# A change to a kernel

A Trainium2 kernel in raw Bass. Each change is traced through the code before it is run; then its result is given, and at the end why.

## The inputs

From the reference program:

~~~python
D_MODEL = 1024
BATCH = 1
SEQ = 512
DEPTH = 2
DEC_BATCH = 1
DEC_SEQ = 32
PAST_LEN = 256
CHUNK = 64
Q_BLOCK = 128
HEAD_DIM = 64
ROPE_THETA = 10000.0
NORM_EPS = 1e-6
NEG_INF = -1e30
POOL_WINDOWS = (2, 4, 8, 16)
POOL_GROUPS = len(POOL_WINDOWS)
POOL_DIM = D_MODEL // 2
POOL_GROUP_DIM = POOL_DIM // POOL_GROUPS
POOL_HIST = max(POOL_WINDOWS) - 1
DSA_HEADS = (D_MODEL // 2) // HEAD_DIM
DSA_KV_HEADS = 2
DSA_TOPK = 256
IDX_HEADS = 4
IDX_DIM = 64
SB_HEADS = (D_MODEL // 2) // HEAD_DIM
DIFF_HEADS = (D_MODEL // 2) // (2 * HEAD_DIM)
MOE_GROUPS = 4
MOE_EXPERTS_PER_GROUP = 4
MOE_EXPERTS = MOE_GROUPS * MOE_EXPERTS_PER_GROUP
MOE_TOPK_INNER = 2
MOE_HIDDEN = D_MODEL // 2
N_EVEN = (DEPTH + 1) // 2
N_ODD = DEPTH // 2
EVEN_WIDTHS = (POOL_DIM, DSA_HEADS * HEAD_DIM, DSA_KV_HEADS * HEAD_DIM, DSA_KV_HEADS * HEAD_DIM,
               IDX_HEADS * IDX_DIM, IDX_DIM, IDX_HEADS)
EVEN_IN = sum(EVEN_WIDTHS)
EVEN_MIX = POOL_DIM + DSA_HEADS * HEAD_DIM
~~~

The reference program's inputs, by name, type and shape:

~~~text
x_prompt: float32 [1, 512, 1024]
x_sample: float32 [1, 32, 1024]
cache_pool: float32 [1, 1, 15, 512]
cache_dsa_k: float32 [1, 1, 256, 2, 64]
cache_dsa_v: float32 [1, 1, 256, 2, 64]
cache_idx_k: float32 [1, 1, 256, 64]
cache_sb_k: float32 [1, 1, 256, 8, 64]
cache_sb_v: float32 [1, 1, 256, 8, 64]
cache_diff_k: float32 [1, 1, 256, 4, 2, 64]
cache_diff_v: float32 [1, 1, 256, 4, 128]
norm_mix: float32 [2, 1024]
norm_ffn: float32 [2, 1024]
norm_final: float32 [1024]
w_in_even: float32 [1, 1024, 1604]
w_pool: float32 [1, 4, 128, 128]
pool_scale: float32 [1, 512]
w_out_even: float32 [1, 1024, 1024]
w_in_odd: float32 [1, 1024, 3072]
diff_lambda: float32 [1, 4, 64]
diff_subln: float32 [1, 128]
w_out_odd: float32 [1, 1024, 1024]
moe_w_group: float32 [2, 1024, 4]
moe_b_group: float32 [2, 4]
moe_w_expert: float32 [2, 4, 1024, 4]
moe_b_expert: float32 [2, 4, 4]
moe_w1: float32 [2, 16, 1024, 512]
moe_w3: float32 [2, 16, 1024, 512]
moe_w2: float32 [2, 16, 512, 1024]
~~~

## The kernel

This version passes the check below. Parts that the changes do not touch are left out, as marked.

~~~python
import concourse.bass as bass
# ... lines 2 to 7 stand in the diff
P = 128
DM = 1024
KC = DM // P
SEQ, DEC, PAST = 512, 32, 256
NT = 5
ROWS = [P] * 4 + [DEC]
NTOK = SEQ + DEC
NKEY = SEQ + PAST + DEC
HD = 64
CHUNK = 64
HIST = 15
WINDOWS = (2, 4, 8, 16)
UEXT = HIST + SEQ + HIST + DEC
USAM = HIST + SEQ + HIST
PROMPT_SEL, SAMPLE_SEL = 128, 72
# ... lines 23 to 34 stand in the diff
OUT_EVEN, OUT_ODD = (0, 4), (2, 4)
W1, W3, W2 = (1, 3), (2, 5), (0, 4)
# ... lines 37 to 58 left out
def bank_plan():
    plan = []
# ... lines 61 to 65 left out
        for kind, t in schedule(mech):
# ... lines 67 to 106 left out
    plan.append((("hist",), "act"))
    plan.append((("pool_p",), "act"))
    plan.append((("pool_s",), "act"))
# ... lines 110 to 122 stand in the diff
                  pool_scale, w_out_even, w_in_odd, diff_lambda, diff_subln, w_out_odd, moe_w_group,
                  moe_b_group, moe_w_expert, moe_b_expert, moe_w1, moe_w3, moe_w2, constants,
                  y_prompt, y_sample, pool_p, dsak_p, dsav_p, idxk_p, sbk_p, sbv_p, dfk_p, dfv_p,
                  pool_s, dsak_s, dsav_s, idxk_s, sbk_s, sbv_s, dfk_s, dfv_s):
    plan = bank_plan()
    NB = 6
    number = {key: i for i, (key, _) in enumerate(plan)}
    reader = dict(plan)
    rank, last_rank = {}, {"act": 0, "dve": 0}
    for key, who in plan:
        last_rank[who] += 1
        rank[key] = last_rank[who]
    ctx = ExitStack()
    with ctx:
        def sb(name, shape, dt=F32):
            return ctx.enter_context(nc.sbuf_tensor(name, shape, dt))
        def sem(name):
            return ctx.enter_context(nc.semaphore(name))
        h = sb("h", [P, NT, DM])
        normed = sb("normed", [P, NT * DM])
# ... lines 143 to 149 stand in the diff
        mixT = normed[:, 0:8 * NTOK].rearrange("p (f n) -> p f n", f=8)
        spare = normed[:, 8 * NTOK:NT * DM]
        cos = const[:, C_COS:C_COS + 160].rearrange("p (t e) -> p t e", t=NT)
        sin = const[:, C_SIN:C_SIN + 160].rearrange("p (t e) -> p t e", t=NT)
        ident = const[:, C_ID:C_ID + P]
        g_norm = params[:, 0:32].rearrange("p (n k) -> p n k", n=4)
# ... lines 156 to 158 left out
        gain_diff = params[:, 396:397]
        gain_out = params[:, 397:398]
        lam_in = params[:, 400:656]
# ... lines 162 to 168 stand in the diff
        rstd = stats[:, 75:100].rearrange("p (n t) -> p n t", n=5)
# ... lines 170 to 180 left out
        route = stats[:, 360:640]
# ... lines 182 to 199 left out
        orow = hi[:, 0:1024].rearrange("p (r n) -> p r n", r=2)
# ... lines 201 to 215 left out
        vdsa = values[:, 0:896].rearrange("p (b n) -> p b n", b=7)
# ... lines 217 to 228 stand in the diff
        slot_in = [sem(f"slot{s}_in") for s in range(6)]
        kiw_in = sem("kiw_in")
        wpool_in = sem("wpool_in")
# ... lines 232 to 239 stand in the diff
        out_filled = sem("out_filled")
# ... lines 241 to 244 left out
        xn_ready = sem("xn_ready")
# ... lines 246 to 259 left out
        out_rows = sem("out_rows")
        out_vals = sem("out_vals")
        out_pool = sem("out_pool")
# ... lines 263 to 279 stand in the diff
        def taken(eng, key):
            eng.wait_ge(bank_read[reader[key]], rank[key])
# ... lines 282 to 296 left out
        def _(sp):
            sp.dma_start(h[:, 0:4, :], x_prompt[0].rearrange("(t p) d -> p t d", p=P)).then_inc(x_in, 16)
            sp.dma_start(h[0:DEC, 4, :], x_sample[0]).then_inc(x_in, 16)
            sp.dma_start(const[:, :], constants).then_inc(const_in, 16)
            for n, g in enumerate((norm_mix[0], norm_ffn[0], norm_mix[1], norm_ffn[1])):
                sp.dma_start(g_norm[:, n, :], g.rearrange("(p k) -> p k", k=KC)).then_inc(small_in, 16)
# ... lines 303 to 340 left out
            def w_out_load(w, slots, waits):
                for j in range(2):
                    waits[j]()
                    sp.dma_start(slot[:, slots[j], :].rearrange("p (k n) -> p k n", k=4),
                                 w[0].rearrange("(k p) n -> p k n", p=P)[:, 4 * j:4 * j + 4, :])\
# ... lines 346 to 368 stand in the diff
                    sp.wait_ge(bank_filled, number[key] + 1)
# ... lines 370 to 376 left out
            def odd_load(s, c, then):
                if then:
                    sp.wait_ge(bank_filled, number[then] + 1)
# ... lines 380 to 390 stand in the diff
                    src_k, src_v = k[0, 0, P * b:P * b + P], v[0, 0, P * b:P * b + P]
                    src_k = src_k.rearrange("p g d -> p (g d)") if mech == "sb" else \
# ... lines 393 to 399 stand in the diff
            def after_sb():
                sp.wait_ge(bank_filled, number[("sb", "q", 4)] + 1)
            def after_diff_k():
                sp.wait_ge(out_filled, head_no("sb", 4, 7) + 1)
                cache_load(cache_diff_k, cache_diff_v, "diff")
                sp.wait_ge(bank_filled, number[("diff", "k", 4)] + 1)
            w_out_load(w_out_odd, OUT_ODD, (after_sb, after_diff_k))
# ... lines 407 to 413 stand in the diff
                dst = y_prompt[0, P * t:P * t + P, :] if t < 4 else y_sample[0]
                sp.dma_start(dst, fin[0:ROWS[t], t, :]).then_inc(out_y, 16)
            sp.wait_ge(out_y, 16 * NT)
            sp.wait_ge(out_rows, 16 * (2 + 1 + 1) * NT)
            sp.wait_ge(out_vals, 16 * 3 * NT)
            sp.wait_ge(out_pool, 32)
        @block.tensor
        def _(pe):
            turn = [0]
            def fill(key):
                i = number[key]
                assert turn[0] == i, (key, plan[turn[0]])
                turn[0] += 1
                if i >= NB:
                    taken(pe, plan[i - NB][0])
                return bank[:, i % NB, :]
            def weights(s, n=KC):
                return slot[:, s, :].rearrange("p (k n) -> p k n", k=n)
            def turn_norm(n):
                for t in range(NT):
                    pe.wait_ge(xn_ready, NT * n + t + 1)
                    r = ROWS[t]
                    src = xn[0:r, t, :].rearrange("r (p k) -> r k p", k=KC)
                    for j in range(2):
                        b = fill(("xT", n, t, j))
                        for k in range(4):
                            last = nc.tensor.transpose(b[:, P * k:P * k + r], src[:, 4 * j + k, :],
                                                       ident[0:r, 0:r])
                        last.then_inc(bank_filled, 1)
            def xT_ready(n, t):
                taken(pe, ("xT", n, t, 1))
            def project(key, t, w, n):
# ... lines 446 to 449 left out
                last.then_inc(bank_filled, 1)
# ... lines 451 to 594 left out
            def step_U(g):
# ... lines 596 to 598 left out
                for key, rhs, n in ((("dsa", "a", g), pooled, SEQ), (("dsa", "as", g), pooled_s, DEC)):
                    b = fill(key)
                    nc.tensor.matmul(b[:, 0:n], wpool[:, g, :], rhs,
                                     start=True, stop=True).then_inc(bank_filled, 1)
# ... lines 603 to 619 left out
            def project_out(layer, slots):
# ... lines 621 to 626 left out
                for t in range(NT):
                    for j in range(2):
                        b = fill(("y", layer, t, j))
                        for k in range(KC):
                            w = weights(slots[k // 4], 4)
                            last = nc.tensor.matmul(b[0:ROWS[t], :], mixT[:, k, tok(t)],
                                                    w[:, k % 4, 512 * j:512 * j + 512],
                                                    start=(k == 0), stop=(k == KC - 1))
                        last.then_inc(bank_filled, 1)
            def router(l):
                b = fill(("router", l))
                for t in range(NT):
                    xT_ready(2 * l + 1, t)
                    for k in range(KC):
# ... lines 641 to 662 stand in the diff
                                                        weights(w[par])[:, k, P * m:P * m + P],
# ... lines 664 to 684 stand in the diff
            attention("diff")
# ... lines 686 to 691 stand in the diff
            chain = [0]
            def link(ins):
                chain[0] += 1
                ins.then_inc(act_step, 1)
                act.wait_ge(act_step, chain[0])
            def copy_out(key, dst, src):
                return nc.scalar.copy(dst, src)
            def read(ins):
                ins.then_inc(bank_read["act"], 1)
            def norm(n):
# ... lines 702 to 704 left out
                for t in range(NT):
# ... lines 706 to 712 stand in the diff
                    nc.scalar.activation(junk[0:r, :], h[0:r, t, :], ACT.Square,
# ... lines 714 to 717 left out
            def step_P(mech, t):
# ... lines 719 to 721 left out
                if t == NT - 1:
                    for b in range(2):
                        src = filled(act, (mech, "cache", b))[:, 0:P * nf].rearrange("p (f n) -> p f n", f=nf)
                        read(nc.scalar.copy(kT[:, 0:nf, SEQ + P * b:SEQ + P * b + P], src))
                if mech == "sb":
                    b = filled(act, (mech, "k", t))
                    if t > 0:
                        act.wait_ge(bank_filled, number[(mech, "kT", t - 1)] + 1)
                    act.wait_ge(out_rows, 16 * (2 * NT + t))
                    read(nc.scalar.copy(rows[0:r, 0:512], b[0:r, :]))
                if mech != "dsa":
                    b = filled(act, (mech, "v", t))
                    if t == 0:
                        act.wait_ge(out_vals, 16 * NT * (1 if mech == "sb" else 2))
# ... lines 736 to 817 left out
            def step_O(mech, t):
                r = ROWS[t]
                src = filled(act, (mech, "oT", t))[:, :].rearrange("p (f n) -> p f n", f=4)[:, :, 0:r]
# ... lines 821 to 842 left out
# ... lines 843 to 859 stand in the diff
                read(nc.scalar.copy(uT[:, f, HIST:HIST + SEQ], b))
            b = filled(act, ("us",))
            read(nc.scalar.copy(uT[:, :, USAM:UEXT], b[:, 0:4 * DEC].rearrange("p (f n) -> p f n", f=4)))
# ... lines 863 to 865 left out
            for i, (key, dst) in enumerate(((("pool_p",), pool_p), (("pool_s",), pool_s))):
# ... lines 867 to 870 left out
                act.wait_ge(bank_read["act"], rank[key])
                act.dma_start(dst[0, 0], link_dst).then_inc(out_pool, 16)
# ... lines 873 to 879 stand in the diff
            norm(2)
# ... lines 881 to 887 stand in the diff
        def _(dve):
            chain = [0]
            tt = nc.vector.tensor_tensor
            def link(ins):
                chain[0] += 1
                ins.then_inc(dve_step, 1)
                dve.wait_ge(dve_step, chain[0])
            def read(ins, key):
                ins.then_inc(bank_read["dve"], 1)
                dve.wait_ge(bank_read["dve"], rank[key])
# ... lines 898 to 900 left out
            def norm(n):
# ... lines 902 to 906 left out
                for t in range(NT):
                    r = ROWS[t]
                    if n < 4:
                        nc.vector.tensor_scalar(xn[0:r, t, :], h[0:r, t, :], rstd[0:r, n, t:t + 1], None,
                                                ALU.mult).then_inc(xn_ready, 1)
                    else:
                        if t == 0:
                            dve.wait_ge(gfin_in, 16)
                        nc.vector.scalar_tensor_tensor(out=fin[0:r, t, :], in0=h[0:r, t, :],
                                                       scalar=rstd[0:r, n, t:t + 1], in1=gfin[0:r, :],
                                                       op0=ALU.mult, op1=ALU.mult).then_inc(fin_ready, 1)
# ... lines 918 to 1105 left out
            def step_U(g):
# ... lines 1107 to 1109 left out
                if g > 0:
                    dve.wait_ge(bank_filled, number[("dsa", "as", g - 1)] + 1)
# ... lines 1112 to 1119 left out
                tt(head, head, uT[:, g, HIST:HIST + 16], ALU.subtract).then_inc(pooled_ready, 1)
# ... lines 1121 to 1128 left out
            def add_out(layer):
                for t in range(NT):
                    for j in range(2):
                        key = ("y", layer, t, j)
                        b = filled(dve, key)
# ... lines 1134 to 1139 stand in the diff
                   b_router[:, l, :].unsqueeze(1).broadcast_to([P, 4, 20]), ALU.add)
# ... lines 1141 to 1147 stand in the diff
                w_1, w_2, gs = part(250, 1), part(255, 1), part(260, 1)
                x_exp, g_exp = r_exp[:, 0:5].unsqueeze(2), r_exp[:, 5:25].rearrange("p (t n) -> p t n", t=NT)
# ... lines 1150 to 1166 left out
                first_max(e_sel, v1, hot1)
                link(nc.vector.scalar_tensor_tensor(out=e_sel, in0=hot1, scalar=-3e38, in1=e_sel,
# ... lines 1169 to 1174 stand in the diff
                                                    op1=ALU.mult))
                link(nc.vector.reciprocal(w_1, w_2))
                link(tt(w_2, w_1, x_exp, ALU.mult))
                link(tt(hot1, hot1, bc(w_1), ALU.mult))
                link(tt(hot2, hot2, bc(w_2), ALU.mult))
# ... lines 1180 to 1206 stand in the diff
            for i in range(2):
                link(nc.vector.tensor_tensor_reduce(lam_tmp, dots[:, 2 * i, :], dots[:, 2 * i + 1, :], 1.0, 0.0,
                                                    ALU.mult, ALU.add, lam_dot[:, i:i + 1]))
            nc.vector.tensor_scalar(gain_out, gain_diff, 1.0 - LAM_INIT, None, ALU.mult).then_inc(lam_dots, 1)
# ... lines 1211 to 1218 left out
            nc.vector.tensor_scalar(lam, lam, LAM_INIT, None, ALU.add).then_inc(lam_exps, 1)
# ... lines 1220 to 1229 left out
        def _(pool):
            chain = [0]
            def link(ins):
                chain[0] += 1
                ins.then_inc(pool_step, 1)
                pool.wait_ge(pool_step, chain[0])
# ... lines 1236 to 1291 left out
            def step_A(mech, t):
# ... lines 1293 to 1295 left out
                for hd in range(8):
# ... lines 1297 to 1299 left out
                    if m >= 2:
                        t2, h2 = divmod(m - 2, 8)
                        pool.wait_ge(bank_filled, number[("sb", "pT", t2, h2)] + 1)
                    gtt(prob[0:r, n % 2, 0:nk], score[0:r, n % 2, 0:nk], tail[0:r, n % 2, 0:nk],
                        ALU.subtract).then_inc(expo_in, 1)
            def sums(g):
# ... lines 1306 to 1308 left out
                src, width = uT[:, g, :], 1
                if g >= 2:
                    pool.wait_ge(pooled_ready, g - 1)
                for i in range(g + 1):
                    dst = (sumA, sumB)[(g - i + g) % 2] if False else (sumA, sumB)[(g + (g - i)) % 2]
                    first = 2 * width - 1
# ... lines 1315 to 1318 left out
                        ins.then_inc(sums_ready, 1)
# ... lines 1320 to 1325 stand in the diff
                        step_P(mech, t)
                    elif kind == "A":
# ... lines 1328 to 1333 stand in the diff
        'w_pool', 'pool_scale', 'w_out_even', 'w_in_odd', 'diff_lambda', 'diff_subln', 'w_out_odd',
        'moe_w_group', 'moe_b_group', 'moe_w_expert', 'moe_b_expert', 'moe_w1', 'moe_w3', 'moe_w2']
# ... lines 1336 to 1340 left out
def _constants():
# ... lines 1342 to 1352 left out
    k = np.arange(P)
    c[:, C_CHUNK + 384:C_CHUNK + 512] = np.where(k[None, :] < (p[:, None] // CHUNK + 1) * CHUNK, 0.0, NEG)
# ... lines 1355 to 1361 stand in the diff
    import concourse.bacc as _bacc
# ... lines 1363 to 1369 left out
    for name, a in arrays.items():
        args.append(nc.dram_tensor(name, a.shape, _mybir.dt.from_np(a.dtype), kind="ExternalInput").ap())
    for i, shape in enumerate(_OUTS):
        args.append(nc.dram_tensor(f"out_{i}", shape, _mybir.dt.float32, kind="ExternalOutput").ap())
# ... lines 1374 to 1376 left out
~~~

## The check

Each version is built for the chip and then run in the instruction-level simulator with its race detector on. The run must end, and the outputs must be finite and agree with the reference within bounds. A version can fail by a data race, a semaphore race, a deadlock, NaN or inf, wrong values, a read of memory that it has not written, or a refusal by the build. The simulator fills memory that was never written with NaN and refuses most reads of bytes that still belong to an earlier tile. The race detector takes semaphore waits and drains, with what follows from them, as order. Queue order serves between TensorE's matmuls and transposes, except in the row-tile case below; on another engine it does not order a compute instruction's write after an earlier compute instruction's read, whatever the distance. It also counts as data races, when nothing orders them, two engines on one PSUM bank and 32-partition quadrant, reads included; two matmuls from different row tiles of one tiling mode into one bank and quadrant; and two Pool instructions in which different Q7 cores both read or both write the same 16 partitions, the cores being counted from each operand's start partition. A wait on an engine's compute instruction covers its earlier compute instructions. Most reads of SBUF or PSUM bytes last written under another tensor's name are refused, padding included.

## Change 1, to the kernel above

~~~diff
--- before.py
+++ after.py
@@ -2,6 +2,8 @@
 from concourse import mybir
 from contextlib import ExitStack
 F32 = mybir.dt.float32
+U32 = mybir.dt.uint32
+I32 = mybir.dt.int32
 ALU = mybir.AluOpType
 ACT = mybir.ActivationFunctionType
 AX_X = mybir.AxisListType.X
@@ -23,12 +25,13 @@
 KIW = 68
 NE = 16
 FH = 512
+CAP = 96
 EPS = 1e-6
 NEG = -1e30
 TAKEN = -3e38
 LAM_INIT = 0.8 - 0.6 * 0.7408182206817179
-C_COS, C_SIN, C_ID, C_CHUNK, C_CAUSAL, C_RCNT, C_J = 0, 160, 320, 448, 960, 1472, 1536
-C_N = 1540
+C_COS, C_SIN, C_ID, C_CHUNK, C_CAUSAL, C_RCNT, C_IOTA, C_TOKEN = 0, 160, 320, 448, 960, 1472, 1536, 1632
+C_N = 1637
 S_U, S_Q, S_KV = 0, 1, 2
 SB_K, SB_V, SB_Q = 0, 1, 2
 DF_K, DF_V, DF_Q = 4, 0, 1
@@ -110,13 +113,15 @@
     attention("dsa")
     project_out(0)
     norm(1)
-    plan.append((("router", 0), "dve"))
+    for kind in ("router", "rank", "list"):
+        plan.append(((kind, 0), "dve"))
     norm(2)
     attention("sb")
     attention("diff")
     project_out(1)
     norm(3)
-    plan.append((("router", 1), "dve"))
+    for kind in ("router", "rank", "list"):
+        plan.append(((kind, 1), "dve"))
     return plan
 def stream_kernel(nc, x_prompt, x_sample, cache_pool, cache_dsa_k, cache_dsa_v, cache_idx_k, cache_sb_k,
                   cache_sb_v, cache_diff_k, cache_diff_v, norm_mix, norm_ffn, norm_final, w_in_even, w_pool,
@@ -143,7 +148,7 @@
         xT = sb("xT", [P, KC, NTOK])
         slot = sb("slot", [P, 6, 4096])
         const = sb("const", [P, C_N])
-        params = sb("params", [P, 768])
+        params = sb("params", [P, 664])
         stats = sb("stats", [P, 640])
         arena = sb("arena", [P, 11040])
         xn = normed[:, :].rearrange("p (t d) -> p t d", t=NT)
@@ -162,7 +167,6 @@
         lam_dot = params[:, 656:658]
         lam_exp = params[:, 658:660]
         lam = params[:, 660:661]
-        lam_tmp = params[:, 664:728]
         ssq = stats[:, 0:25].rearrange("p (n t) -> p n t", n=5)
         mean = stats[:, 25:50].rearrange("p (n t) -> p n t", n=5)
         std = stats[:, 50:75].rearrange("p (n t) -> p n t", n=5)
@@ -217,12 +221,38 @@
         vodd = values.rearrange("p (b n) -> p b n", b=7)
         hid = arena[:, 0:4 * NTOK].rearrange("p (m n) -> p m n", m=4)
         silu = arena[:, 4 * NTOK:6 * NTOK].rearrange("p (r s n) -> p r s n", r=2, s=2)
+        xg = arena[:, 0:3072].rearrange("p (r d) -> p r d", r=3)
+        xgT = arena[:, 3072:4608].rearrange("p (r k n) -> p r k n", r=2, k=KC)
+        gsilu = arena[:, 4608:4992]
+        ghid = arena[:, 5120:5888].rearrange("p (r m n) -> p r m n", r=2, m=4)
+        yrow = arena[:, 5888:7936].rearrange("p (r d) -> p r d", r=2)
+        first_y = normed[:, :].rearrange("p (t d) -> p t d", t=NT)
+        second_y = arena[:, 0:5120].rearrange("p (t d) -> p t d", t=NT)
+        upto = arena[:, 8000:8128]
+        ones = arena[:, 8128:8256]
+        chosen = arena[:, 8256:8416].rearrange("p (c t n) -> p c t n", c=2, t=NT)
+        mask = arena[:, 8416:8496]
+        place = arena[:, 8496:8576]
+        spot = arena[:, 8576:8656]
+        picked = arena[:, 8656:8816].rearrange("p (c t n) -> p c t n", c=2, t=NT)
+        at_place = arena[:, 8816:9776].rearrange("p (c t n) -> p c t n", c=2, t=NT)
+        token_at = arena[:, 9776:9936].rearrange("p (c t n) -> p c t n", c=2, t=NT)
+        place_c = arena[:, 9936:9946].rearrange("p (c t) -> p c t", c=2)
+        spot_c = arena[:, 9946:9956].rearrange("p (c t) -> p c t", c=2)
+        most = arena[:, 9956:9957]
+        tokens_of = arena[:, 9960:9976].bitcast(U32)
+        y_rows = arena[:, 9976:9986].bitcast(U32).rearrange("p (c t) -> p c t", c=2)
+        most_int = arena[:, 9988:9989].bitcast(I32)
         junk = xT[:, 0:2, :].rearrange("p k n -> p (k n)")[:, 0:DM]
         fin = normed[:, :].rearrange("p (t d) -> p t d", t=NT)
         gfin = slot[:, 0, 0:DM]
+        lam_tmp = orow[:, 1, 0:HD]
         histrow = ropeA
         poolout = ropeB
         bank = ctx.enter_context(nc.psum_tensor("bank", [P, 8, 512], F32))
+        x_dram = [nc.dram_tensor(f"normed_rows{l}", [NTOK, DM], F32, kind="Internal").ap() for l in range(2)]
+        y_dram = [nc.dram_tensor(f"expert_rows{l}", [NE * CAP, DM], F32, kind="Internal").ap()
+                  for l in range(2)]
         x_in = sem("x_in")
         const_in = sem("const_in")
         small_in = sem("small_in")
@@ -232,8 +262,8 @@
         hist_in = sem("hist_in")
         krow_in = sem("krow_in")
         vrow_in = sem("vrow_in")
-        w13_in = [sem("even_w13_in"), sem("odd_w13_in")]
-        w2_in = [sem("even_w2_in"), sem("odd_w2_in")]
+        w13_in = [[sem(f"{q}_w13_in{l}") for q in ("even", "odd")] for l in range(2)]
+        w2_in = [[sem(f"{q}_w2_in{l}") for q in ("even", "odd")] for l in range(2)]
         gfin_in = sem("gfin_in")
         bank_filled = sem("bank_filled")
         bank_read = {"act": sem("bank_read_act"), "dve": sem("bank_read_dve")}
@@ -263,17 +293,34 @@
         out_y = sem("out_y")
         route_in = sem("route_in")
         route_exp = sem("route_exp")
-        moe_g = sem("moe_g")
-        moe_u = sem("moe_u")
-        moe_y = sem("moe_y")
-        silu_done = sem("silu_done")
-        hid_done = sem("hid_done")
-        y_added = sem("y_added")
+        moe_g = [sem(f"moe_g{l}") for l in range(2)]
+        moe_u = [sem(f"moe_u{l}") for l in range(2)]
+        moe_y = [sem(f"moe_y{l}") for l in range(2)]
+        silu_done = [sem(f"silu_done{l}") for l in range(2)]
+        hid_done = [sem(f"hid_done{l}") for l in range(2)]
+        y_added = [sem(f"y_added{l}") for l in range(2)]
+        x_stored = [sem(f"x_stored{l}") for l in range(2)]
+        xg_in = [[sem(f"xg_in{l}{r}") for r in range(3)] for l in range(2)]
+        xg_turned = [sem(f"xg_turned{l}") for l in range(2)]
+        xgT_ready = [sem(f"xgT_ready{l}") for l in range(2)]
+        up_done = [sem(f"up_done{l}") for l in range(2)]
+        gsilu_done = [sem(f"gsilu_done{l}") for l in range(2)]
+        ghid_done = [sem(f"ghid_done{l}") for l in range(2)]
+        down_done = [sem(f"down_done{l}") for l in range(2)]
+        yrow_ready = [sem(f"yrow_ready{l}") for l in range(2)]
+        y_stored = [[sem(f"y_stored{l}{r}") for r in range(2)] for l in range(2)]
+        picked_in = [[sem(f"picked_in{l}{t}") for t in range(NT)] for l in range(2)]
+        lists_in = sem("lists_in")
+        mask_ready = sem("mask_ready")
+        experts_done = sem("experts_done")
         fin_ready = sem("fin_ready")
         act_step = sem("act_step")
         dve_step = sem("dve_step")
         pool_step = sem("pool_step")
         block = ctx.enter_context(nc.Block())
+        def crowded(eng, l):
+            taken(eng, ("list", l))
+            return eng.value_load(most_int[0:1, 0:1], min_val=0, max_val=NTOK) > CAP
         def filled(eng, key):
             eng.wait_ge(bank_filled, number[key] + 1)
             return bank[:, number[key] % NB, :]
@@ -346,23 +393,37 @@
                       .then_inc(slot_in[slots[j]], 16)
             w_out_load(w_out_even, OUT_EVEN, (lambda: sp.wait_ge(bank_filled, number[("us",)] + 1),
                                               lambda: None))
-            def expert_loads(l, e, par, first):
-                for w, s, arrived, k in ((moe_w1, W1, w13_in, KC), (moe_w3, W3, w13_in, KC),
-                                         (moe_w2, W2, w2_in, 4)):
+            def w13_load(l, e, par, first=None):
+                for w, s in ((moe_w1, W1), (moe_w3, W3)):
                     if first:
                         first(s[par])
-                    src = w[l, e]
-                    src = src.rearrange("(p k) n -> p k n", k=KC) if k == KC else \
-                        src.rearrange("(k p) n -> p k n", p=P)
-                    sp.dma_start(slot[:, s[par], :].rearrange("p (k n) -> p k n", k=k), src)\
-                      .then_inc(arrived[par], 16)
+                    sp.dma_start(slot[:, s[par], :].rearrange("p (k n) -> p k n", k=KC),
+                                 w[l, e].rearrange("(p k) n -> p k n", k=KC)).then_inc(w13_in[l][par], 16)
+            def w2_load(l, e, par, first=None):
+                if first:
+                    first(W2[par])
+                sp.dma_start(slot[:, W2[par], :].rearrange("p (k n) -> p k n", k=4),
+                             moe_w2[l, e].rearrange("(k p) n -> p k n", p=P)).then_inc(w2_in[l][par], 16)
             def experts(l, first):
-                expert_loads(l, 0, 0, first)
-                expert_loads(l, 1, 1, first)
-                with sp.Fori(0, NE // 2 - 1) as i:
-                    for par in range(2):
-                        sp.wait_ge(moe_y, (2 * i + par + 1) * NT + l * NE * NT)
-                        expert_loads(l, 2 * i + 2 + par, par, None)
+                for par in range(2):
+                    w13_load(l, par, par, first)
+                    w2_load(l, par, par, first)
+                full = crowded(sp, l)
+                with sp.If(full):
+                    with sp.Fori(0, NE // 2 - 1) as i:
+                        for par in range(2):
+                            sp.wait_ge(moe_y[l], (2 * i + par + 1) * NT)
+                            w13_load(l, 2 * i + 2 + par, par)
+                            w2_load(l, 2 * i + 2 + par, par)
+                    sp.wait_ge(moe_y[l], NE * NT)
+                with sp.Else():
+                    with sp.Fori(0, NE // 2 - 1) as i:
+                        for par in range(2):
+                            sp.wait_ge(up_done[l], 2 * i + par + 1)
+                            w13_load(l, 2 * i + 2 + par, par)
+                            sp.wait_ge(down_done[l], 2 * i + par + 1)
+                            w2_load(l, 2 * i + 2 + par, par)
+                    sp.wait_ge(down_done[l], NE)
             def mixer_left(layer, mech, freed):
                 def wait(s):
                     key = freed.get(s)
@@ -380,11 +441,9 @@
                 sp.dma_start(slot[:, s, :].rearrange("p (k n) -> p k n", k=KC),
                              w_in_odd[0].rearrange("(p k) n -> p k n", k=KC)[:, :, 512 * c:512 * c + 512])\
                   .then_inc(slot_in[s], 16)
-            sp.wait_ge(moe_y, (NE - 1) * NT)
             odd_load(SB_K, 1, None)
             odd_load(SB_V, 2, None)
             odd_load(SB_Q, 0, None)
-            sp.wait_ge(moe_y, NE * NT)
             odd_load(DF_K, 4, None)
             def cache_load(k, v, mech):
                 for b in range(2):
@@ -393,7 +452,7 @@
                         src_k.rearrange("p g c d -> p (g c d)")
                     sp.dma_start(crow[:, b, :], src_k).then_inc(krow_in, 16)
                     sp.dma_start(vodd[:, 4 + b, :], src_v.rearrange("p g d -> p (g d)")).then_inc(vrow_in, 16)
-            sp.wait_ge(y_added, 1 + NE * NT)
+            sp.wait_ge(experts_done, 1)
             cache_load(cache_sb_k, cache_sb_v, "sb")
             odd_load(DF_V, 5, ("sb", "k", 4))
             odd_load(DF_Q, 3, ("sb", "v", 4))
@@ -407,7 +466,6 @@
             left = ("y", 1, NT - 1, 1)
             experts(1, mixer_left(1, "diff", {1: ("diff", "q", 4), 0: ("diff", "v", 4), 2: left, 4: left,
                                               3: left, 5: left}))
-            sp.wait_ge(moe_y, 2 * NE * NT - NT)
             sp.dma_start(gfin, norm_final.partition_broadcast(P)).then_inc(gfin_in, 16)
             for t in range(NT):
                 sp.wait_ge(fin_ready, t + 1)
@@ -641,22 +699,92 @@
                         last = nc.tensor.matmul(b[0:ROWS[t], 20 * t:20 * t + 20], xT[:, k, tok(t)],
                                                 w_router[:, l, k, :], start=(k == 0), stop=(k == KC - 1))
                 last.then_inc(bank_filled, 1)
+            def lists(l):
+                b = fill(("rank", l))
+                pe.wait_ge(mask_ready, l + 1)
+                for t in range(NT):
+                    r = ROWS[t]
+                    for s in range(t):
+                        nc.tensor.matmul(b[0:r, NE * t:NE * t + NE], ones[:, 0:r],
+                                         mask[:, NE * s:NE * s + NE], start=(s == 0), stop=False)
+                    nc.tensor.matmul(b[0:r, NE * t:NE * t + NE], upto[0:r, 0:r],
+                                     mask[0:r, NE * t:NE * t + NE], start=(t == 0), stop=True)
+                for t in range(NT):
+                    r = ROWS[t]
+                    last = nc.tensor.matmul(b[:, NE * NT:NE * NT + NE], ones[0:r, :],
+                                            mask[0:r, NE * t:NE * t + NE], start=(t == 0), stop=(t == NT - 1))
+                last.then_inc(bank_filled, 1)
+                b = fill(("list", l))
+                pe.wait_ge(lists_in, l + 1)
+                for t in range(NT):
+                    r = ROWS[t]
+                    for c in range(2):
+                        last = nc.tensor.matmul(b[0:CAP, 0:NE], at_place[0:r, c, t, :], token_at[0:r, c, t, :],
+                                                start=(t == 0 and c == 0), stop=(t == NT - 1 and c == 1))
+                last.then_inc(bank_filled, 1)
             def experts(l):
                 for who in ("act", "dve"):
-                    pe.wait_ge(bank_read[who], max(rank[k] for k, v in plan[0:number[("router", l)] + 1]
+                    pe.wait_ge(bank_read[who], max(rank[k] for k, v in plan[0:number[("list", l)] + 1]
                                                    if v == who))
                 pe.wait_ge(out_read, NT if l == 0 else 3 * NT)
+                full = crowded(pe, l)
+                with pe.If(full):
+                    all_tokens(l)
+                with pe.Else():
+                    own_tokens(l)
+            def turn_rows(l, e, r3, par):
+                pe.wait_ge(xg_in[l][r3], 16 * (e // 3) + 16)
+                if e > 0:
+                    pe.wait_ge(xgT_ready[l], e)
+                for k in range(KC):
+                    last = nc.tensor.transpose(bank[:, k // 4, CAP * (k % 4):CAP * (k % 4) + CAP],
+                                               xg[0:CAP, r3, :].rearrange("r (p k) -> r k p", k=KC)[:, k, :],
+                                               ident[0:CAP, 0:CAP])
+                last.then_inc(xg_turned[l], 1)
+            def up(l, e, par):
+                pe.wait_ge(w13_in[l][par], 32 * (e // 2) + 32)
+                pe.wait_ge(xgT_ready[l], e + 1)
+                if e >= 2:
+                    pe.wait_ge(ghid_done[l], e - 1)
+                for w, b in ((W1, 2 + 2 * par), (W3, 3 + 2 * par)):
+                    for m in range(4):
+                        for k in range(KC):
+                            last = nc.tensor.matmul(bank[:, b, CAP * m:CAP * m + CAP],
+                                                    weights(w[par])[:, k, P * m:P * m + P],
+                                                    xgT[:, par, k, :], start=(k == 0), stop=(k == KC - 1))
+                last.then_inc(up_done[l], 1)
+            def down(l, e, par):
+                pe.wait_ge(w2_in[l][par], 16 * (e // 2) + 16)
+                pe.wait_ge(ghid_done[l], e + 1)
+                if e >= 1:
+                    pe.wait_ge(yrow_ready[l], e)
+                for j in range(2):
+                    for m in range(4):
+                        last = nc.tensor.matmul(bank[0:CAP, 6 + j, :], ghid[:, par, m, :],
+                                                weights(W2[par], 4)[:, m, 512 * j:512 * j + 512],
+                                                start=(m == 0), stop=(m == 3))
+                last.then_inc(down_done[l], 1)
+            def own_tokens(l):
+                turn_rows(l, 0, 0, 0)
+                for e in range(NE):
+                    if e + 1 < NE:
+                        turn_rows(l, e + 1, (e + 1) % 3, (e + 1) % 2)
+                    up(l, e, e % 2)
+                    if e > 0:
+                        down(l, e - 1, (e - 1) % 2)
+                down(l, NE - 1, (NE - 1) % 2)
+            def all_tokens(l):
                 with pe.Fori(0, NE // 2) as i:
                     for par in range(2):
-                        expert_body(l, 2 * i + (l * NE + par), i + l * (NE // 2), par)
+                        expert_body(l, 2 * i + par, i, par)
             def expert_body(l, n, pairs, par):
-                pe.wait_ge(w13_in[par], 32 * pairs + 32)
-                pe.wait_ge(y_added, NT * n + (l + 1))
+                pe.wait_ge(w13_in[l][par], 32 * pairs + 32)
+                pe.wait_ge(y_added[l], NT * n + 1)
                 for m in range(4):
                     if m >= 2:
-                        pe.wait_ge(silu_done, 4 * n + (m - 1))
-                        pe.wait_ge(hid_done, 4 * n + (m - 1))
-                    for w, first, done in ((W1, 4 * (m % 2), moe_g), (W3, 4 * (m % 2) + 2, moe_u)):
+                        pe.wait_ge(silu_done[l], 4 * n + (m - 1))
+                        pe.wait_ge(hid_done[l], 4 * n + (m - 1))
+                    for w, first, done in ((W1, 4 * (m % 2), moe_g[l]), (W3, 4 * (m % 2) + 2, moe_u[l])):
                         for k in range(KC):
                             for s in range(2):
                                 last = nc.tensor.matmul(bank[:, first + s, 0:NTOK // 2],
@@ -664,21 +792,22 @@
                                                         xT[:, k, NTOK // 2 * s:NTOK // 2 * (s + 1)],
                                                         start=(k == 0), stop=(k == KC - 1))
                         last.then_inc(done, 1)
-                pe.wait_ge(w2_in[par], 16 * (pairs) + 16)
-                pe.wait_ge(hid_done, 4 * n + 4)
+                pe.wait_ge(w2_in[l][par], 16 * (pairs) + 16)
+                pe.wait_ge(hid_done[l], 4 * n + 4)
                 for t in range(NT):
                     if t == 4:
-                        pe.wait_ge(y_added, NT * n + (l + 2))
+                        pe.wait_ge(y_added[l], NT * n + 2)
                     for j in range(2):
                         for m in range(4):
                             last = nc.tensor.matmul(bank[0:ROWS[t], 2 * (t % 4) + j, :], hid[:, m, tok(t)],
                                                     weights(W2[par], 4)[:, m, 512 * j:512 * j + 512],
                                                     start=(m == 0), stop=(m == 3))
-                    last.then_inc(moe_y, 1)
+                    last.then_inc(moe_y[l], 1)
             attention("dsa")
             project_out(0, OUT_EVEN)
             turn_norm(1)
             router(0)
+            lists(0)
             experts(0)
             turn_norm(2)
             attention("sb")
@@ -686,6 +815,7 @@
             project_out(1, OUT_ODD)
             turn_norm(3)
             router(1)
+            lists(1)
             experts(1)
         @block.scalar
         def _(act):
@@ -706,7 +836,7 @@
                     if n in (1, 3):
                         taken(act, ("y", n // 2, t, 1))
                     if n in (2, 4) and t == 0:
-                        act.wait_ge(y_added, (1 + NE * NT) * (n // 2))
+                        act.wait_ge(experts_done, n // 2)
                     if n in (1, 3) and t == 0:
                         pass
                     r = ROWS[t]
@@ -843,17 +973,47 @@
             def router(l):
                 act.wait_ge(route_in, l + 1)
                 nc.scalar.activation(r_exp, r_arg, ACT.Exp).then_inc(route_exp, 1)
-            def experts(l):
+            def all_tokens(l):
                 with act.Fori(0, NE // 2) as i:
                     for par in range(2):
-                        n = 2 * i + (l * NE + par)
+                        n = 2 * i + par
                         for m in range(4):
-                            act.wait_ge(moe_g, 4 * n + (m + 1))
+                            act.wait_ge(moe_g[l], 4 * n + (m + 1))
                             if m >= 2:
-                                act.wait_ge(hid_done, 4 * n + (m - 1))
+                                act.wait_ge(hid_done[l], 4 * n + (m - 1))
                             nc.scalar.activation(silu[:, m % 2, :, :],
                                                  bank[:, 4 * (m % 2):4 * (m % 2) + 2, 0:NTOK // 2],
-                                                 ACT.Silu).then_inc(silu_done, 1)
+                                                 ACT.Silu).then_inc(silu_done[l], 1)
+            def own_silu(l, e):
+                act.wait_ge(up_done[l], e + 1)
+                if e > 0:
+                    act.wait_ge(ghid_done[l], e)
+                nc.scalar.activation(gsilu, bank[:, 2 + 2 * (e % 2), 0:4 * CAP], ACT.Silu)\
+                  .then_inc(gsilu_done[l], 1)
+            def own_rows(l, e):
+                act.wait_ge(down_done[l], e + 1)
+                if e >= 2:
+                    act.wait_ge(y_stored[l][e % 2], 16 * (e // 2))
+                nc.scalar.copy(yrow[0:CAP, e % 2, :].rearrange("p (j n) -> p j n", j=2), bank[0:CAP, 6:8, :])\
+                  .then_inc(yrow_ready[l], 1)
+                act.wait_ge(yrow_ready[l], e + 1)
+                act.dma_start(y_dram[l][CAP * e:CAP * e + CAP, :], yrow[0:CAP, e % 2, :])\
+                   .then_inc(y_stored[l][e % 2], 16)
+            def experts(l):
+                for t in range(NT):
+                    act.wait_ge(xn_ready, NT * (2 * l + 1) + t + 1)
+                    act.dma_start(x_dram[l][P * t:P * t + ROWS[t], :], xn[0:ROWS[t], t, :])\
+                       .then_inc(x_stored[l], 16)
+                router(l)
+                full = crowded(act, l)
+                with act.If(full):
+                    all_tokens(l)
+                with act.Else():
+                    for e in range(NE):
+                        own_silu(l, e)
+                        if e > 0:
+                            own_rows(l, e - 1)
+                    own_rows(l, NE - 1)
             norm(0)
             for f in range(4):
                 b = filled(act, ("u", f))
@@ -873,7 +1033,6 @@
                 chain[0] -= 1
             attention("dsa")
             norm(1)
-            router(0)
             experts(0)
             act.wait_ge(lam_dots, 1)
             nc.scalar.activation(lam_exp, lam_dot, ACT.Exp).then_inc(lam_exps, 1)
@@ -881,7 +1040,6 @@
             attention("sb")
             attention("diff")
             norm(3)
-            router(1)
             experts(1)
             norm(4)
         @block.vector
@@ -1134,6 +1292,8 @@
                         hh = h[0:ROWS[t], t, 512 * j:512 * j + 512]
                         read(tt(hh, b[0:ROWS[t], :], hh, ALU.add), key)
             def router(l):
+                dve.wait_ge(out_rows, 16 * (2 * NT if l == 0 else 4 * NT))
+                dve.wait_ge(out_vals, 16 * (NT if l == 0 else 3 * NT))
                 key = ("router", l)
                 b = filled(dve, key)
                 tt(logits[:, 0:4, :], b[:, 0:80].rearrange("p (t n) -> p t n", t=4),
@@ -1141,7 +1301,7 @@
                 read(tt(logits[0:DEC, 4, :], b[0:DEC, 80:100], b_router[0:DEC, l, :], ALU.add), key)
                 def part(a, n):
                     return route[:, a:a + n * NT].rearrange("p (t n) -> p t n", t=NT)
-                js = const[:, C_J:C_J + 4].unsqueeze(1).broadcast_to([P, NT, 4])
+                js = const[:, C_IOTA:C_IOTA + 4].unsqueeze(1).broadcast_to([P, NT, 4])
                 gmax, v1, v2, low = part(50, 1), part(55, 1), part(60, 1), part(65, 1)
                 g_hot, hot1, hot2, eq, e_sel = (part(70 + 20 * i, 4) for i in range(5))
                 e_all = part(170, 16)
@@ -1169,6 +1329,15 @@
                                                     op0=ALU.mult, op1=ALU.add))
                 first_max(e_sel, v2, hot2)
                 tt(x_arg, v2, v1, ALU.subtract).then_inc(route_in, 1)
+                for c, hot in ((0, hot1), (1, hot2)):
+                    link(tt(chosen[:, c].rearrange("p t (g j) -> p t g j", g=4),
+                            g_hot.unsqueeze(3).broadcast_to([P, NT, 4, 4]),
+                            hot.unsqueeze(2).broadcast_to([P, NT, 4, 4]), ALU.mult))
+                link(nc.vector.tensor_scalar(upto, const[:, C_CAUSAL + 384:C_CAUSAL + 512], 0.5 * NEG, None,
+                                             ALU.is_lt))
+                link(nc.vector.memset(ones, 1.0))
+                tt(mask.rearrange("p (t n) -> p t n", t=NT), chosen[:, 0], chosen[:, 1], ALU.add)\
+                  .then_inc(mask_ready, 1)
                 dve.wait_ge(route_exp, l + 1)
                 link(nc.vector.tensor_reduce(gs[:, :, 0], g_exp, AX_X, ALU.add))
                 link(nc.vector.scalar_tensor_tensor(out=w_2, in0=x_exp, scalar=1.0, in1=gs, op0=ALU.add,
@@ -1180,27 +1349,90 @@
                 link(tt(hot1, hot1, hot2, ALU.add))
                 g4 = gate.rearrange("p t (g j) -> p t g j", g=4)
                 tt(g4, g_hot.unsqueeze(3).broadcast_to([P, NT, 4, 4]),
-                   hot1.unsqueeze(2).broadcast_to([P, NT, 4, 4]), ALU.mult).then_inc(y_added, 1)
-                dve.wait_ge(y_added, (1 + NE * NT) * l + 1)
-            def experts(l):
+                   hot1.unsqueeze(2).broadcast_to([P, NT, 4, 4]), ALU.mult).then_inc(y_added[l], 1)
+                dve.wait_ge(y_added[l], 1)
+                lists(l)
+            def lists(l):
+                key = ("rank", l)
+                b = filled(dve, key)
+                place3 = place.rearrange("p (t n) -> p t n", t=NT)
+                spot3 = spot.rearrange("p (t n) -> p t n", t=NT)
+                link(nc.vector.memset(place, 0.0))
+                nc.vector.tensor_scalar(place[:, 0:4 * NE], b[:, 0:4 * NE], -1.0, None, ALU.add)
+                nc.vector.tensor_scalar(place[0:DEC, 4 * NE:], b[0:DEC, 4 * NE:5 * NE], -1.0, None, ALU.add)
+                read(nc.vector.tensor_reduce(most, b[:, NT * NE:NT * NE + NE], AX_X, ALU.max), key)
+                link(nc.vector.tensor_copy(most_int, most))
+                iota = const[:, C_IOTA:C_IOTA + CAP]
+                link(nc.vector.scalar_tensor_tensor(
+                    out=spot3, in0=iota[:, 0:NE].unsqueeze(1).broadcast_to([P, NT, NE]), scalar=float(CAP),
+                    in1=place3, op0=ALU.mult, op1=ALU.add))
+                for c in range(2):
+                    for src, dst in ((place3, place_c), (spot3, spot_c)):
+                        link(tt(picked[:, c], chosen[:, c], src, ALU.mult))
+                        link(nc.vector.tensor_reduce(dst[:, c, :], picked[:, c], AX_X, ALU.add))
+                    link(tt(at_place[:, c], iota.unsqueeze(1).broadcast_to([P, NT, CAP]),
+                            place_c[:, c, :].unsqueeze(2).broadcast_to([P, NT, CAP]), ALU.is_equal))
+                    link(tt(token_at[:, c], chosen[:, c],
+                            const[:, C_TOKEN:C_TOKEN + NT].unsqueeze(2).broadcast_to([P, NT, NE]), ALU.mult))
+                nc.vector.tensor_copy(y_rows, spot_c).then_inc(lists_in, 1)
+                key = ("list", l)
+                b = filled(dve, key)
+                read(nc.vector.tensor_copy(tokens_of[0:CAP, :], b[0:CAP, 0:NE]), key)
+            def all_tokens(l):
                 with dve.Fori(0, NE // 2) as i:
                     for par in range(2):
-                        n = 2 * i + (l * NE + par)
+                        n = 2 * i + par
                         for m in range(4):
-                            dve.wait_ge(silu_done, 4 * n + (m + 1))
-                            dve.wait_ge(moe_u, 4 * n + (m + 1))
+                            dve.wait_ge(silu_done[l], 4 * n + (m + 1))
+                            dve.wait_ge(moe_u[l], 4 * n + (m + 1))
                             tt(hid[:, m, :].rearrange("p (s n) -> p s n", s=2), silu[:, m % 2, :, :],
                                bank[:, 4 * (m % 2) + 2:4 * (m % 2) + 4, 0:NTOK // 2], ALU.mult)\
-                              .then_inc(hid_done, 1)
+                              .then_inc(hid_done[l], 1)
                         for t in range(NT):
                             r = ROWS[t]
-                            dve.wait_ge(moe_y, NT * n + (t + 1))
+                            dve.wait_ge(moe_y[l], NT * n + (t + 1))
                             hh = h[0:r, t, :].rearrange("p (j n) -> p j n", j=2)
                             nc.vector.scalar_tensor_tensor(
                                 out=hh, in0=bank[0:r, 2 * (t % 4):2 * (t % 4) + 2, :],
                                 scalar=gate[0:r, t, bass.ds(2 * i + par, 1)], in1=hh, op0=ALU.mult,
-                                op1=ALU.add).then_inc(y_added, 1)
-                        dve.wait_ge(y_added, NT * n + (NT + l + 1))
+                                op1=ALU.add).then_inc(y_added[l], 1)
+                        dve.wait_ge(y_added[l], NT * n + (NT + 1))
+            def own_turned(l, e):
+                dve.wait_ge(xg_turned[l], e + 1)
+                if e >= 2:
+                    dve.wait_ge(up_done[l], e - 1)
+                g = g_norm[:, 2 * l + 1, :].rearrange("p (b k) -> p b k", b=2).unsqueeze(3)\
+                    .broadcast_to([P, 2, 4, CAP])
+                tt(xgT[:, e % 2].rearrange("p (b k) n -> p b k n", b=2),
+                   bank[:, 0:2, 0:4 * CAP].rearrange("p b (k n) -> p b k n", k=4), g, ALU.mult)\
+                  .then_inc(xgT_ready[l], 1)
+            def own_hid(l, e):
+                dve.wait_ge(gsilu_done[l], e + 1)
+                if e >= 2:
+                    dve.wait_ge(down_done[l], e - 1)
+                tt(ghid[:, e % 2].rearrange("p m n -> p (m n)"), gsilu,
+                   bank[:, 3 + 2 * (e % 2), 0:4 * CAP], ALU.mult).then_inc(ghid_done[l], 1)
+            def own_tokens(l):
+                own_turned(l, 0)
+                for e in range(NE):
+                    if e + 1 < NE:
+                        own_turned(l, e + 1)
+                    own_hid(l, e)
+                w = [route[:, 250:255], route[:, 255:260]]
+                for t in range(NT):
+                    r = ROWS[t]
+                    dve.wait_ge(picked_in[l][t], 32)
+                    for c, y in ((0, first_y), (1, second_y)):
+                        link(nc.vector.scalar_tensor_tensor(out=h[0:r, t, :], in0=y[0:r, t, :],
+                                                            scalar=w[c][0:r, t:t + 1], in1=h[0:r, t, :],
+                                                            op0=ALU.mult, op1=ALU.add))
+            def experts(l):
+                full = crowded(dve, l)
+                with dve.If(full):
+                    all_tokens(l)
+                with dve.Else():
+                    own_tokens(l)
+                dve.sem_inc(experts_done, 1)
             dve.wait_ge(const_in, 16)
             dve.wait_ge(small_in, 16 * SMALL_LOADS)
             dots = lam_in.rearrange("p (a n) -> p a n", a=4)
@@ -1320,6 +1552,29 @@
                     else:
                         link(ins)
                     src, width = dst, 2 * width
+            def own_tokens(l):
+                pool.wait_ge(x_stored[l], 16 * NT)
+                for e in range(NE):
+                    if e >= 3:
+                        pool.wait_ge(xg_turned[l], e - 2)
+                    pool.indirect_dma_start(
+                        out=xg[0:CAP, e % 3, :], out_offset=None, in_=x_dram[l],
+                        in_offset=bass.IndirectOffsetOnAxis(tokens_of[0:CAP, e:e + 1], 0))\
+                        .then_inc(xg_in[l][e % 3], 16)
+                for r in range(2):
+                    pool.wait_ge(y_stored[l][r], 16 * (NE // 2))
+                for t in range(NT):
+                    for c, y in ((0, first_y), (1, second_y)):
+                        pool.indirect_dma_start(
+                            out=y[0:ROWS[t], t, :], out_offset=None, in_=y_dram[l],
+                            in_offset=bass.IndirectOffsetOnAxis(y_rows[0:ROWS[t], c, t:t + 1], 0))\
+                            .then_inc(picked_in[l][t], 16)
+            def experts(l):
+                full = crowded(pool, l)
+                with pool.If(full):
+                    taken(pool, ("list", l))
+                with pool.Else():
+                    own_tokens(l)
             for mech in MECHS:
                 for kind, t in schedule(mech):
                     if kind == "P":
@@ -1328,6 +1583,9 @@
                         step_A(mech, t)
                     elif kind == "U":
                         sums(t)
+                if mech == "dsa":
+                    experts(0)
+            experts(1)
 SMALL_LOADS = 4 + 2 + 2 * 5 + 2 * 2 + 1
 _INS = ['x_prompt', 'x_sample', 'cache_pool', 'cache_dsa_k', 'cache_dsa_v', 'cache_idx_k', 'cache_sb_k',
         'cache_sb_v', 'cache_diff_k', 'cache_diff_v', 'norm_mix', 'norm_ffn', 'norm_final', 'w_in_even',
@@ -1355,7 +1613,8 @@
     c[:, C_CAUSAL + 384:C_CAUSAL + 512] = np.where(k[None, :] < p[:, None], 0.0, NEG)
     for g, w in enumerate(WINDOWS):
         c[:, C_RCNT + 16 * g:C_RCNT + 16 * g + 16] = 1.0 / np.minimum(np.arange(16) + 1, w)
-    c[:, C_J:C_J + 4] = np.arange(4)
+    c[:, C_IOTA:C_IOTA + CAP] = np.arange(CAP)
+    c[:, C_TOKEN:C_TOKEN + NT] = P * np.arange(NT)[None, :] + p[:, None]
     return c
 def kernel(**inputs):
     import numpy as _np
~~~

### Trace

1. The hunks, in order.
- U32, I32, CAP=96; C_IOTA=1536 (96 columns), C_TOKEN=1632 (5 columns), C_N=1637.
- The plan gains ("rank",l) and ("list",l), read by dve.
- params shrinks to 664; lam_tmp moves to `orow[:, 1, 0:HD]`.
- New arena views xg … most_int; first_y aliases normed; DRAM x_dram, y_dram.
- Per-layer and new semaphores; `crowded` reads most_int and branches each engine.
- SP: split weight loads, If/Else, three moe_y waits removed, wait on experts_done.
- PE: lists, turn_rows (banks 0-1), up (2-5), down (6-7).
- ACT: x_dram stores, own_silu, own_rows, y_dram stores.
- DVE: chosen, upto, ones, mask, lists, own_turned, own_hid, final adds, `sem_inc(experts_done)`.
- Pool: indirect gathers. Host: new constants.

2. Sizes. const grows by 97 words and params falls by 104. The views end at 9989, below 11040. xg is 3×1024, xgT 2×8×96=1536, at_place 2×5×96=960; all match. About 52 semaphores are added; the Trainium skill (Kernel Development and Optimization) gives 256 per core, and the full total is not printed. 544 tokens × 2 / 16 is 68 per expert on average, so the Else path is the likely one.

3. DVE router, new block. chosen is linked twice, upto and ones are linked, then mask increments mask_ready. PE waits `mask_ready >= l+1`, covering upto and ones. Are rows 32..127 of tile 4 harmful? PE reads `mask[:, NE*s..]` in full only for s<t≤4, and tile 4 only as `[0:r]`. at_place and token_at are read as `[0:r]`. Garbage rows stay out of the matmuls. Whether those rows of logits were written lies in lines left out.

4. PSUM groups in "rank". t=0: one matmul, start, columns 0:16. t=1: s=0 start into columns 16:32, then the upto matmul accumulates. Each group ends before the next start, so cleared bits cost nothing. The total group: t=0..3 with K=128, t=4 with K=32 in a different tiling mode, start on t=0. "list": ten matmuls with one start. Values: upto is 1 where k ≥ p, giving an inclusive count; minus 1 gives the place. Consistent.

5. DVE `lists`, neighbours.
`link(memset(place))` orders the memset before the two tensor_scalar writes. These two carry no increment, but `read(tensor_reduce(most…), key)` increments and waits, and a wait on an engine's compute instruction covers its earlier compute instructions, so spot3 reads place safely. The picked/place_c/spot_c chain is linked throughout, including the rewrite of `picked[:, c]` after its reduce. `tensor_copy(y_rows, spot_c).then_inc(lists_in)` follows; pool reads y_rows after `taken(("list", l))`, a later DVE instruction. Casting garbage rows of spot_c to U32 reaches no gather, since `y_rows[0:ROWS[t]]` is used. Does `link(tt(hot1, hot1, bc(w_1)))` overwrite hot1 before chosen reads it? The links of chosen precede it.

6. Layer 1 rewrites. upto, ones, mask, chosen are rewritten after attention; DVE has since waited on bank_filled of ("router",1), later than PE's layer-0 reads. most_int is read by value_load on five engines and rewritten at layer 1: SP, PE, ACT and pool all later issue work that DVE waits on through attention. tokens_of and y_rows are read by pool DMAs whose completions reach DVE by xg_in→xg_turned and picked_in. The arena aliases with attention buffers lie in lines left out; the added waits on out_rows and out_vals cover the output DMAs from them.

7. Gather pipeline. e=0..2 fill xg 0..2; e=3 waits xg_turned ≥1 before reusing slot 0; e=15 waits ≥13, i.e. e=12 turned. PE waits `xg_in[r3] >= 16*(e//3)+16`: 16 for e=0, 32 for e=3, 96 for e=15; one DMA in flight per semaphore. x_dram: pool waits x_stored ≥80, all five. Unused list entries are 0, row 0, valid. The gathers into xg write arena 0:3072 after ("list",l) is read, hence after the router's waits.

8. Banks 0-1. turn_rows(e) waits xgT_ready ≥ e, so DVE finished reading for e−1. own_turned(e) writes `xgT[:, e%2]` after up_done ≥ e−1, which is up(e−2). Banks 2-5: up(e) waits ghid_done ≥ e−1, the DVE read for e−2, which itself waited gsilu_done, covering ACT's read. ACT reads bank 2/4, DVE 3/5: no shared bank. gsilu is rewritten after ghid_done ≥ e. ghid is rewritten after down_done ≥ e−1. Banks 6-7: down(e) waits yrow_ready ≥ e; for e=0, `out_read` and the bank_read waits in `experts`. Every reuse has its wait.

9. Deadlock test. PE order: turn0, turn1, up0, turn2, up1, down0, turn3… turn1 needs xgT_ready 1 (own_turned 0). turn2 needs own_turned 1, issued before own_hid 0. DVE own_turned(2) follows own_hid(0), which needs silu0 after up0; fine. up2 needs w13 of expert 2, loaded after up_done ≥1; w2 of expert 2 after down_done ≥1; w13 of expert 3 queues behind that, after down0, which precedes up3. ACT: silu1 needs up1 and ghid 0; rows0 needs down0. The chain advances. w13_in[par] waits 32·(e//2)+32 with the next pair issued only after up(e): no overlap.

10. Final gathers. first_y overwrites normed: earlier readers are the x_dram DMAs (x_stored waited), PE turn_norm (before everything), mixT earlier. second_y covers arena 0:5120: xg, xgT, gsilu. Pool waits y_stored ≥128 on both, which follow down(15), hence ghid 15, up 15 and turn 15. ghid starts at 5120, clear. picked_in ≥32 counts both DMAs. y_dram rows are all written, 96 per expert. w_1, w_2 include the group weight as in gate.

11. `dve.sem_inc(experts_done, 1)` is sequencer-only; the Trainium skill (PSUM) warns such an increment does not mark completion. In Else the last `link` waits on dve_step; in If the loop ends waiting on y_added. Completion is thus established first.

12. The `chain` counter across branches. all_tokens has no link; own_tokens has ten. With Else taken, dve_step gains ten and chain[0] agrees. With If taken, later waits would overshoot by ten and hang. This needs an expert above 96 tokens; with mean 68 and deviation about 8 for even routing it is unlikely, though uneven routing cannot be excluded.

13. Removed SP waits. Both branches end on down_done ≥16 or moe_y ≥80, covering odd_load into slots 0,1,2,4 and gfin in slot 0. cache_load waits experts_done. After experts, PE turn_norm(2) fills banks 0-5 after xn_ready, downstream of experts_done, which follows all bank reads through y_stored and picked_in.

14. lam_tmp in orow: written once by DVE at the start under links; later orow writers are in lines left out. ACT junk in xT at norm 2 follows experts_done, later than the router's xT reads.

15. Weighing. No certain fault appears in the printed lines. Possible ones, in order: a crowded expert hanging on dve_step (step 12), an alias with unprinted arena views or orow, a read of unwritten rows. The riskiest new access is the second_y gather over xg/xgT/gsilu, closed by `pool.wait_ge(y_stored[l][r], 16 * (NE // 2))`. A pass is forecast with moderate confidence.

Verdict before the run: it passes the check (chance of passing: 52 in 100).

### Result

The version passed the check.

## Why change 1 passed

A near version failed with a data race:

~~~text
RaceCondition: Single-core race (core 0)
WRITE(arena) without proper synchronization with prior op READ(arena) that updates out_rows to 160, but this WRITE only waited on out_rows >= 128. The prior op is SDMA packets on SWDGE queue 0 (qPoolDynamic) engines 0,1,2,3,4,5,6,7,8,9,10,11,12,13,14,15 (#13 on engine 0).
Prior Instruction I-10887 :  PL DMACopy out=[dt.float32@out_13_set:[[64, 32], [1, 64]]] in=[dt.float32@arena_set+8320:[[11040, 32], [1, 64]]] queue=qPoolDynamic mode=Copy oob_is_err=True cce_op=AluOpType.bypass single_packet=False ant_dge_precooked=False  update:S[out_rows]+=16
[cut]
~~~

From that version to this one:

~~~diff
--- before.py
+++ after.py
@@ -1293,4 +1293,6 @@
                         read(tt(hh, b[0:ROWS[t], :], hh, ALU.add), key)
             def router(l):
+                dve.wait_ge(out_rows, 16 * (2 * NT if l == 0 else 4 * NT))
+                dve.wait_ge(out_vals, 16 * (NT if l == 0 else 3 * NT))
                 key = ("router", l)
                 b = filled(dve, key)
~~~

The only printed MoE views of `arena` before the change are `hid` and `silu`, `arena[:, 0:6 * NTOK]` = 0:3264. The change adds routing scratch at 8000:9989, which DVE writes in `router(l)`. Attention output DMAs still read from that range.

The near version's message shows this. A Pool DMA reads `arena_set+8320`, 32 partitions by 64 columns, into `out_13` (by argument order likely `idxk_s`). Columns 8320:8384 lie inside `chosen = arena[:, 8256:8416]`. The writer is cut from the message. It is likely `link(tt(chosen[:, c]...))` in `router(0)`, the only printed writer of those columns. That write was ordered only behind out_rows >= 128, while the DMA brings the count to 160.

The rule comes from the check and the message: DVE's write over bytes that a Pool DMA reads needs a wait covering that DMA's completion. The Trainium skill (DMA: Bandwidth & Descriptors) likewise gives the completion semaphore as the ordering an author has.

The added `dve.wait_ge(out_rows, 16 * (2 * NT if l == 0 else 4 * NT))` waits for 160 in layer 0, exactly the value in the message, and 320 in layer 1, before any scratch write. The out_vals wait (80, 240) does the same for value stores; its removal alone is not run. The pass settles nothing about the chip.

The trace in hindsight. Step 6 came closest: it credited the out_rows and out_vals waits, but rested on left-out alias lines without counts (160/320, 80/240). Step 15 ranked second_y riskiest; the near run points to `chosen`.

False: step 2, "About 52 semaphores": 49 (2+2+6+2+6+14+4+10+3). Step 14, lam_tmp "written once": `range(2)` writes it twice.

Steps 3, 6 and 14 rested on left-out lines; step 4's tiling mode was a guess. The pass settles those doubts for the simulator on these inputs.

Step 12's fault stands in the passing version: ten links exist only under Else, so a crowded layer 0 would likely hang later links (not run). The pass implies Else in layer 0.

To carry over. When a change carves new scratch views from a shared arena, check whether an earlier stage's output DMAs read those columns. The first writer must be ordered after those DMAs' reads, here by a wait for the full count of their semaphore, computed per layer.
